# A change to a kernel

A Trainium2 kernel in Tile. Each change is traced through the code before it is run; then its result is given, and at the end why.

## The inputs

From the reference program:

~~~python
D_MODEL = 1024
BATCH = 1
SEQ = 1024
DEPTH = 1
GDN_HEAD_K = 128
GDN_HEAD_V = 128
GDN_HEADS = D_MODEL // GDN_HEAD_V
GDN_CONV = 4
GDN_CHUNK = 64
GDN_QK_DIM = GDN_HEADS * GDN_HEAD_K
GDN_V_DIM = GDN_HEADS * GDN_HEAD_V
GDN_CONV_DIM = 2 * GDN_QK_DIM + GDN_V_DIM
ATT_HEAD_DIM = 128
ATT_HEADS = D_MODEL // ATT_HEAD_DIM
ATT_KV_HEADS = 2
ATT_Q_DIM = ATT_HEADS * ATT_HEAD_DIM
ATT_KV_DIM = ATT_KV_HEADS * ATT_HEAD_DIM
IDX_HEADS = 8
IDX_DIM = 64
TOPK_MAX = 256
Q_BLOCK = 128
ROPE_THETA = 500000.0
ROPE_FRACTION = 4
D_FF = 4 * D_MODEL
EPS = 1e-6
IN_SPLITS = (GDN_CONV_DIM, GDN_V_DIM, GDN_HEADS, GDN_HEADS,
             ATT_Q_DIM, ATT_KV_DIM, ATT_KV_DIM,
             IDX_HEADS * IDX_DIM, IDX_DIM, IDX_HEADS,
             D_MODEL, D_MODEL)
IN_PROJ_DIM = (GDN_CONV_DIM + GDN_V_DIM + 2 * GDN_HEADS + ATT_Q_DIM + 2 * ATT_KV_DIM
               + IDX_HEADS * IDX_DIM + IDX_DIM + IDX_HEADS + 2 * D_MODEL)
kernel_name = "hybrid_gdn_dsa_gated_merge"
def setup_inputs(seed: int = 0) -> dict:
    key = jax.random.key(seed)
    ks = jax.random.split(key, 14)
    f32 = jnp.float32
    def gain(k, n):
        return 1.0 + 0.02 * jax.random.normal(k, (DEPTH, n), f32)
    x = jax.random.normal(ks[0], (BATCH, SEQ, D_MODEL), f32)
    norm_mix_g = gain(ks[1], D_MODEL)
    w_in = jax.random.normal(ks[2], (DEPTH, D_MODEL, IN_PROJ_DIM), f32) * D_MODEL ** -0.5
    conv_w = jax.random.normal(ks[3], (DEPTH, GDN_CONV, GDN_CONV_DIM), f32) * GDN_CONV ** -0.5
    a_log = jnp.log(jax.random.uniform(ks[4], (DEPTH, GDN_HEADS), f32, 1.0, 16.0))
    dt = jnp.exp(jax.random.uniform(ks[5], (DEPTH, GDN_HEADS), f32, math.log(1e-3), math.log(1e-1)))
    dt_bias = dt + jnp.log(-jnp.expm1(-dt))
    gdn_norm_g = gain(ks[6], GDN_HEAD_V)
    q_norm_g = gain(ks[7], ATT_HEAD_DIM)
    k_norm_g = gain(ks[8], ATT_HEAD_DIM)
    w_out = jax.random.normal(ks[9], (DEPTH, D_MODEL, D_MODEL), f32) * D_MODEL ** -0.5
    norm_mlp_g = gain(ks[10], D_MODEL)
    w_mlp_up = jax.random.normal(ks[11], (DEPTH, D_MODEL, D_FF), f32) * D_MODEL ** -0.5
    w_mlp_down = jax.random.normal(ks[12], (DEPTH, D_FF, D_MODEL), f32) * D_FF ** -0.5
    return {"x": x, "norm_mix_g": norm_mix_g, "w_in": w_in, "conv_w": conv_w,
            "a_log": a_log, "dt_bias": dt_bias, "gdn_norm_g": gdn_norm_g,
            "q_norm_g": q_norm_g, "k_norm_g": k_norm_g, "w_out": w_out,
            "norm_mlp_g": norm_mlp_g, "w_mlp_up": w_mlp_up, "w_mlp_down": w_mlp_down}
def setup_inputs(seed=0):
    import zlib
    import numpy as np
    out = dict(_drawn_inputs(seed))
    spreads = {}
    factors = {'norm_mix_g': 3.883,
     'gdn_norm_g': 8.0,
     'q_norm_g': 8.0,
     'k_norm_g': 8.0,
     'norm_mlp_g': 11.997}
    for name, (base, spread) in spreads.items():
        noise = np.random.default_rng([zlib.crc32(name.encode()), seed]).standard_normal(out[name].shape)
        drawn = base * np.exp(spread * noise) if base else spread * noise
        out[name] = __import__('jax').numpy.asarray(drawn.astype(out[name].dtype))
    for name, factor in factors.items():
        out[name] = (out[name] * factor).astype(out[name].dtype)
    return out
~~~

## The kernel

This version passes the check below. Parts that the changes do not touch are left out, as marked.

~~~python
import math
from contextlib import ExitStack
import numpy as np
import concourse.bass as bass
import concourse.tile as tile
from concourse import mybir
F32 = mybir.dt.float32
F32R = mybir.dt.float32r
BF16 = mybir.dt.bfloat16
F16 = mybir.dt.float16
I32 = mybir.dt.int32
AF = mybir.ActivationFunctionType
OP = mybir.AluOpType
AX = mybir.AxisListType
PSUM = bass.MemoryType.PSUM
DRAM = bass.MemoryType.DRAM
P = 128
S = 1024
D = 1024
NB = S // P
KT = D // P
HALF = 512
# ... lines 23 to 42 left out
def body(tc, a, out, dbg=None):
# ... lines 44 to 46 left out
    def pool(name, bufs=1, side=None, space=None):
        kw = {}
        if space is not None:
            kw["space"] = space
        elif side is not None:
            kw["side"] = side
        if space is not DRAM:
            kw["reuse_waits"] = "tile"
        es = ExitStack()
        p = es.enter_context(tc.tile_pool(name=name, bufs=bufs, **kw))
        return p, es
# ... lines 58 to 66 left out
    padl, padl_es = pool("padl", side="left")
    G.memset(padl.tile([P, 32], F32, name="padl"), 0.0)
    cst, cst_es = pool("cst", side="left")
    dr, dr_es = pool("dr", space=DRAM)
    htp, ht_es = pool("htp", side="left")
    mkp, mk_es = pool("mkp", side="left")
    scp, sc_es = pool("scp", side="left")
    w8, w8_es = pool("w8", side="right")
    ix, ix_es = pool("ix", side="right")
    pd, pd_es = pool("pd", bufs=2, space=PSUM)
# ... lines 77 to 79 left out
        return w8.tile(shape, dt, name=f"w{i}")
    wv = Weave(tc)
    V_, A_, G_, PE_, SY_ = (wv.engine(e, n) for e, n in ((V, "V"), (A, "A"), (G, "G"), (PE, "PE"), (SY, "SY")))
# ... lines 83 to 85 left out
        for _ in range(3):
# ... lines 87 to 105 left out
    nss, nms, nr = (cst.tile([P, NB], F32, name=n) for n in ("nss", "nms", "nr"))
# ... lines 107 to 133 left out
    def loads():
        SY_.dma_start(ident, a["c_ident"])
        after(("ident",))
        for half in range(2):
            if half == 0:
                ts = [ix.tile([P, NB, 256], F32, name="pj", bufs=2).rearrange("p a b -> p (a b)") for _ in range(2)]
# ... lines 140 to 166 left out
    def after(key):
        wv.add(0, later(wv.busy["SY"] + SY_LATENCY, key))
# ... lines 169 to 173 left out
        ps = pd.tile([P, 4, P], F32, name="dd")
# ... lines 175 to 177 left out
    def vectors():
        yield ("vrow",)
        pv = p1.tile([P, 4, P], F32, name="tp")
# ... lines 181 to 186 left out
    def norm1(half):
        bs = slice(half * 4, half * 4 + 4)
        for tb in range(4 * half, 4 * half + 4):
# ... lines 190 to 200 left out
        for tb in range(4 * half, 4 * half + 4):
# ... lines 202 to 220 left out
        V_.scalar_tensor_tensor(ht_lo[k][half], ps, g, ht_hi[k][half].bitcast(F32), op0=OP.mult, op1=OP.subtract)
# ... lines 222 to 248 left out
    def dense():
        jobs = [(0, 0), (1, 0), (0, 1), (1, 1), (1, 2)]
        jobs += [(u, t) for u in range(2, len(units)) for t in range(3 if u == 2 else 4)]
        for u, t2 in jobs:
# ... lines 253 to 255 left out
            if u == 0:
# ... lines 257 to 268 left out
                wv.add(1, drain(outs[u][:, t2 * HALF:(t2 + 1) * HALF], ps, ("half", t2)))
# ... lines 270 to 294 left out
            wv.add(1, drain(outs[u][:, 2 * t2:2 * t2 + 2, :], ps, ("pout", u, t2)))
            if t2 == outs[u].shape[1] // 2 - 1:
# ... lines 297 to 323 left out
    def misc_post():
        misc = outs[0]
        for half in range(2):
            yield ("half", half)
            ps = p1.tile([P, 4, P], F32, name="tp")
# ... lines 329 to 339 left out
        for o in (0, 64):
            A_.activation(khh[:, :, o:o + 64], mt[:, :, 16:80], AF.Copy)
            yield
            V_.tensor_tensor(kll[:, :, o:o + 64], mt[:, :, 16:80], khh[:, :, o:o + 64].bitcast(F32),
                             op=OP.subtract)
        yield
        for nm, src in (("ikh", khh), ("ikl", kll)):
            t = ix.tile([P, S], F32R, name=nm)
            for half in range(2):
                ps = p1.tile([P, 4, P], F32, name="tp")
# ... lines 350 to 364 left out
        V_.tensor_scalar(gu, gt, 1.0, None, op0=OP.add)
        V_.tensor_scalar(beta, beta, 1.0, None, op0=OP.add)
# ... lines 367 to 371 left out
        V_.tensor_tensor(gt, gt, gd, op=OP.subtract)
        V_.reciprocal(gu, gu)
        yield
        V_.tensor_tensor(gt, gt, gu, op=OP.mult)
        yield
        V_.tensor_tensor(gl_, gl_, gt, op=OP.add)
        yield
        V_.scalar_tensor_tensor(gl_, gx, 0.0, gl_, op0=OP.max, op1=OP.add)
# ... lines 380 to 383 left out
        pg = p1.tile([P, 4, P], F32, name="tp")
# ... lines 385 to 391 left out
        V_.tensor_tensor(c64(egd), pg[:, 1, :64], c64(gc), op=OP.subtract)
# ... lines 393 to 395 left out
        pg = p1.tile([P, 4, P], F32, name="tp")
# ... lines 397 to 403 left out
    def iq_post(u, out):
# ... lines 405 to 423 left out
        for qb in range(2, NB):
            n = (qb + 1) * P
            if qb % 2 == 0:
                yield
                qs = ix.tile([P, 2, 4, P], F32R, name="iqs", bufs=1)
                s_ = slice(qb - 2, qb)
                A_.activation(qs[:, :, :, 0:64], q[:, s_], AF.Copy)
                yield
                V_.tensor_tensor(qs[:, :, :, 64:128], q[:, s_], qs[:, :, :, 0:64].bitcast(F32), op=OP.subtract)
                yield
            ps = p1.tile([P, 4, P], F32, name="tp")
# ... lines 435 to 441 left out
            for i in range(4):
                pq = ps_.tile([P, S], F32, name="sq")
# ... lines 444 to 449 left out
                rl = ix.tile([P, S], F32, name="irl", bufs=2)
# ... lines 451 to 456 left out
    def proj_post(u, nm, t):
# ... lines 458 to 462 left out
        if nm != "av":
# ... lines 464 to 466 left out
            ss = ix.tile([P, NB, 2], F32, name="hss", bufs=2)
            for b in range(NB):
                yield "A"
                for hh in range(2):
                    junk = ix.tile([P, P], BF16, name="hj")
                    A_.activation(junk, v[:, b, hh, :], AF.Square, accum_out=ss[:, b, hh:hh + 1])
            yield
            sf = ss.rearrange("p b h -> p (b h)")
# ... lines 475 to 488 left out
    MK = dr.tile([NB, P, S], BF16, name="MK")
# ... lines 490 to 494 left out
    def search(cs, act):
# ... lines 496 to 498 left out
        for bit in range(31, -1, -1):
# ... lines 500 to 503 left out
            if act is None:
                for qb in range(2, 6):
                    yield "V"
                    junk = scp.tile([P, S], F16, name="tkeq")
# ... lines 508 to 510 left out
            else:
                yield "A"
                n = (act + 1) * P
                junk = scp.tile([P, S], F16, name="tkcm")
# ... lines 515 to 533 left out
        junk = scp.tile([P, S], F16, name="tkeq")
# ... lines 535 to 547 left out
        V_.tensor_tensor(ni, ni, ti, op=OP.bitwise_xor)
        yield
        V_.tensor_tensor(ni, ni, tm, op=OP.bitwise_and)
        yield
        V_.tensor_tensor(ti, ti, ni, op=OP.bitwise_xor)
        yield
        wv.done("search", act)
    def select():
# ... lines 556 to 559 left out
        for qb in range(2, NB):
            yield "V"
            junk = scp.tile([P, S], F16, name="tkeq")
# ... lines 563 to 566 left out
        for qb in range(2, NB):
            n = (qb + 1) * P
            th = thr[:, qb - 2:qb - 1]
            eq = scp.tile([P, S], F16, name="tkeq")
            cum = scp.tile([P, S], F16, name="tkcm")
            yield "V"
            V_.tensor_scalar(eq[:, :n], scores[qb], th, None, op0=OP.is_equal)
# ... lines 574 to 579 left out
            V_.scalar_tensor_tensor(eq[:, :n], scores[qb], th, cum[:, :n], op0=OP.is_gt, op1=OP.add)
# ... lines 581 to 584 left out
        for qb in range(2):
# ... lines 586 to 594 left out
    for half in range(2):
# ... lines 596 to 598 left out
    for c in ((slice(0, 4), None), (slice(4, 5), 6), (slice(5, 6), 7)):
        wv.add(8, search(*c))
    wv.add(8, select())
    M1 = [dr.tile([4, P, S], F32, name=f"M1_{g}") for g in range(2)]
    SG = [dr.tile([4, P, S], F32, name=f"SG_{g}") for g in range(2)]
# ... lines 604 to 606 left out
    st = [dict() for _ in range(H)]
# ... lines 608 to 615 left out
    def wtile(kind, u):
        i = {"r": (2, 3), "h": (6, 0), "l": (7, 4)}[kind][u % 2]
        return slot(i, [P, KT, P], F32 if kind == "r" else F32R)
# ... lines 619 to 623 left out
    def gweights():
# ... lines 625 to 627 left out
        for u in range(len(gunits)):
# ... lines 629 to 638 left out
            V_.tensor_tensor(lo, graws[u % 2], hi.bitcast(F32), op=OP.subtract)
# ... lines 640 to 644 left out
    def gdense():
        yield ("pdense", len(units) - 1)
        for u in range(len(gunits)):
# ... lines 648 to 651 left out
            for half in range(2):
# ... lines 653 to 656 left out
                for k in range(KT):
                    h_, l_ = hi[:, k, :], lo[:, k, :]
                    for l, r in ((h_, ht_hi[k][half]), (h_, ht_lo[k][half]), (l_, ht_hi[k][half])):
                        PE_.matmul(ps, l, r, start=n == 0, stop=n == 3 * KT - 1)
# ... lines 661 to 666 left out
    def gate(u):
        h, c = gunits[u]
        if c == "z":
            if h > 1:
                yield ("out", h - 2)
            zzs[h] = slot((1, 5)[h % 2], [P, S], F32)
        for half in range(2):
            hs = slice(half * HALF, (half + 1) * HALF)
            yield ("half", (u, half))
            yield 0.2
            th = tp.tile([P, HALF], F32, name="th", bufs=2)
            A_.activation(th, cus[u, half], AF.Tanh, scale=0.5)
            yield
            if c == "b":
                V_.tensor_scalar(th, th, 1.0, 0.5, op0=OP.add, op1=OP.mult)
                yield
                SY_.dma_start(SG[h // 4][h % 4][:, hs], th)
            else:
                V_.scalar_tensor_tensor(zzs[h][:, hs], th, 1.0, cus[u, half] if c == "z" else zzs[h][:, hs],
# ... lines 686 to 689 left out
    def conv(u):
# ... lines 691 to 696 left out
        cu = gq.tile([P, 3 + S], F32, name="cu", bufs=2)
        G_.memset(cu[:, 0:3], 0.0)
        for half in range(2):
# ... lines 700 to 711 left out
        o = (gq if c == "v" else gp).tile([P, S], F32, name={"k": "kt", "q": "qt", "v": "t4"}[c],
                                          bufs={"k": 3, "q": 2, "v": 1}[c])
        A_.activation(o, cu[:, 0:S], AF.Copy, scale=cw[0])
        for j in range(1, 4):
            yield
            yield "V"
            V_.scalar_tensor_tensor(o, cu[:, j:j + S], cw[j], o, op0=OP.mult, op1=OP.add)
        yield
        yield "A"
        A_.activation(cu[:, 0:S], o, AF.Tanh, scale=0.5)
        yield
        yield "V"
        V_.scalar_tensor_tensor(o, cu[:, 0:S], 1.0, o, op0=OP.add, op1=OP.mult)
# ... lines 725 to 728 left out
    def keys(h):
# ... lines 730 to 733 left out
        es = gp.tile([P, NB, P], F32, name="es", bufs=2)
# ... lines 735 to 737 left out
        SY_.dma_start(es, GC.rearrange("(b h o) p -> h o b p", h=H, o=1)[h].to_broadcast([P, NB, P]))
        dma = ("es", h)
        after(dma)
        for half in range(2):
            yield tt.ready
            ps, slot_ = tt.get()
# ... lines 744 to 753 left out
            tt.free(slot_)
        yield dma
        for b in range(NB):
            A_.activation(es[:, b, :], es[:, b, :], AF.Abs, bias=ngc[:, b, h:h + 1])
            if b % 2:
                yield
            if b % 4 == 3:
                A_.activation(es[:, b - 3:b + 1, :], es[:, b - 3:b + 1, :], AF.Exp, scale=-1.0)
# ... lines 762 to 772 left out
        V_.tensor_tensor(ck, rk, av, op=OP.mult)
        V_.tensor_scalar(av, av, 0.5, None, op0=OP.mult)
        yield
        V_.scalar_tensor_tensor(nb_, ck, -1.0, eg[:, :, h], op0=OP.mult, op1=OP.mult)
        for half in range(2):
            yield tt.ready
            ps, slot_ = tt.get()
# ... lines 780 to 783 left out
            for i in range(4):
                b = half * 4 + i
                V_.scalar_tensor_tensor(am[:, b, :], ps[:, i, :], ck[:, b:b + 1], es[:, b, :],
# ... lines 787 to 789 left out
            tt.free(slot_)
        for half in range(2):
            hs = slice(half * 4, half * 4 + 4)
            G_.affine_select(es[:, hs, :], es[:, hs, :], pattern=[[0, 4], [1, P]], compare_op=OP.is_ge,
                             fill=0.0, base=0, channel_multiplier=-1)
        yield
        st[h].update(kd=kd, aq=es, am=am, av=av, nb=nb_, um=um)
# ... lines 797 to 810 left out
        for j in range(31):
# ... lines 812 to 814 left out
            G_.tensor_tensor(sx[:, :w, j + 1:], sx[:, :w, j + 1:], stmp[:, :w, :m], op=OP.subtract)
# ... lines 816 to 826 left out
    def join(h):
# ... lines 828 to 835 left out
        ys = gq.tile([P, NB, 32], F32, name="ys", bufs=1)
        yp = pj_.tile([P, NB, 32], F32, name="jj")
        for p_ in range(2):
            lo_, hi_ = slice(64 * p_, 64 * p_ + 32), slice(64 * p_ + 32, 64 * p_ + 64)
# ... lines 840 to 843 left out
        for p_ in range(2):
            lo_ = slice(64 * p_, 64 * p_ + 32)
            A_.activation(ys[lo_], yp[lo_], AF.Copy)
        yield
        xp = pj_.tile([P, NB, 32], F32, name="jj")
        for p_ in range(2):
            lo_ = slice(64 * p_, 64 * p_ + 32)
            for b in range(NB):
                PE_.matmul(xp[lo_, b, :], t64[lo_, b, 0:32], ys[lo_, b, :], start=True, stop=True,
                           tile_position=(64 * p_, 64 * p_))
        for b in range(NB):
            PE_.matmul(xp[32:64, b, :], ys[0:32, b, :], t64[0:32, b, 0:32], start=True, stop=True,
                       tile_position=(0, 32))
        yield
        for p_ in range(2):
            lo_, hi_ = slice(64 * p_, 64 * p_ + 32), slice(64 * p_ + 32, 64 * p_ + 64)
# ... lines 860 to 878 left out
    def queries(h):
# ... lines 880 to 885 left out
        for half in range(2):
            hs = slice(half * 4, half * 4 + 4)
            yield tt.ready
            ps, slot_ = tt.get()
# ... lines 890 to 898 left out
            tt.free(slot_)
            yield tt.ready
            ps, slot_ = tt.get()
# ... lines 902 to 906 left out
            tt.free(slot_)
# ... lines 908 to 910 left out
    def values(h):
# ... lines 912 to 917 left out
        for half in range(2):
            yield tt.ready
            ps, slot_ = tt.get()
# ... lines 921 to 928 left out
            tt.free(slot_)
# ... lines 930 to 983 left out
    def output(h):
# ... lines 985 to 996 left out
        for half in range(2):
            yield tt.ready
            ps, slot_ = tt.get()
# ... lines 1000 to 1002 left out
            hs = slice(half * HALF, (half + 1) * HALF)
            V_.scalar_tensor_tensor(og[:, hs], ps.rearrange("p a b -> p (a b)"), g025, zzs[h][:, hs],
                                    op0=OP.mult, op1=OP.mult)
            tt.free(slot_)
# ... lines 1007 to 1012 left out
    wv.run(until=("stored", len(units) - 1))
    ps_es.close()
    p1_es.close()
    ix_es.close()
    tp, tp_es = pool("tp", side="right")
    gp, gp_es = pool("gp", side="right")
    gq, gq_es = pool("gq", side="right")
# ... lines 1020 to 1025 left out
    wv.run(until=("join", H - 1))
    wv.run(until=("masks",))
    for es in (gq_es, sc_es, mk_es):
        es.close()
    pB, pB_es = pool("pB", side="left")
    last = len(gunits) - 1
    kTh = [pB.tile([P, S], F32R, name=f"kTh{g}") for g in range(2)]
    kTl = [pB.tile([P, S], F32R, name=f"kTl{g}") for g in range(2)]
    vh = [pB.tile([P, NB, P], F32R, name="vh0"), None]
    vl = [pB.tile([P, NB, P], F32R, name="vl0"), None]
    ATT = [(qb, g) for qb in (7, 0, 6, 1, 5, 2, 3, 4) for g in range(2)]
    first = 1 - ATT[-1][0] // 4
    NA = len(ATT)
    xslot = (1, 5, 2, 3, 6, 7, 0, 4)
    x1, lds, woh, wol = {}, {}, {}, {}
    def kprep():
        for half in range(2):
            t = slot(1, [P, 4, 256], F32)
            SY_.dma_start(t, KD.rearrange("(b p) c -> p b c", p=P)[:, half * 4:half * 4 + 4, :])
            hs = slice(half * HALF, (half + 1) * HALF)
            yield
            for g in range(2):
                yield tt.ready
                ps, slot_ = tt.get()
# ... lines 1050 to 1055 left out
                V_.tensor_tensor(kTl[g][:, hs], pf, kTh[g][:, hs].bitcast(F32), op=OP.subtract)
                tt.free(slot_)
        wv.done("K")
        yield from vprep(0)
    def vprep(g):
# ... lines 1061 to 1066 left out
        G_.tensor_tensor(vl[g], t, vh[g].bitcast(F32), op=OP.subtract)
        yield
        wv.done("V", g)
    def loadq():
        for idx, (qb, g) in enumerate(ATT):
# ... lines 1072 to 1076 left out
            if g == 0:
                if idx > 3:
                    yield ("smax", idx - 3)
                mk = pB.tile([P, S], BF16, name="mk", bufs=2)
# ... lines 1081 to 1085 left out
    def loadm():
        for idx, (qb, g) in enumerate(ATT):
# ... lines 1088 to 1091 left out
            ts = slice(qb * P, (qb + 1) * P)
            for nm, src in (("sg", SG), ("m1", M1)):
                lds[nm, idx] = pA.tile([P, 4, P], F32, name=nm, bufs=2)
                SY_.dma_start(lds[nm, idx], src[g][:, :, ts].rearrange("h p c -> p h c"))
            yield
            wv.done("ml", idx)
    def loadx():
        for j in range(NB):
            yield ("wosplit", j)
            qb = ATT[2 * j][0]
            x1[qb] = slot(xslot[j], [P, D], F32)
            SY_.dma_start(x1[qb], x[qb * P:(qb + 1) * P, :])
            yield
            wv.done("x", qb)
    def wout_weights():
        free = [("V", 1), ("out", H - 1), ("w", last), ("w", last), ("dense", last - 1), ("dense", last - 1)]
        stage = []
        for k in range(KT):
# ... lines 1110 to 1112 left out
        for k in range(KT):
            wo_ = halves(hpair(f"hh{k}")), halves(hpair(f"hl{k}"))
            for c in range(2):
                cs = slice(c * HALF, (c + 1) * HALF)
# ... lines 1117 to 1119 left out
                (V_, G_)[c].tensor_tensor(wol[k, c], stage[k][:, cs], woh[k, c].bitcast(F32), op=OP.subtract)
            wv.done("wosplit", k)
    def score():
        npr = 0
        for idx, (qb, g) in enumerate(ATT):
            n = (qb + 1) * P
            yield ("ql", idx)
            yield ss.ready
            ps, slot_ = ss.get()
# ... lines 1129 to 1137 left out
            V_.tensor_tensor(qlo, ps, qh.bitcast(F32), op=OP.subtract)
            yield
            ss.free(slot_)
            for i in range(4):
                if npr >= 7:
                    yield ("pv", (npr - 7) // 4)
                pi = pA.tile([P, S], F32, name="pr", bufs=7)
                npr += 1
                mx = pA.tile([P, 2], F32, name="mx", bufs=8)
                cuts = [(c0, min(n, c0 + HALF)) for c0 in range(0, n, HALF)]
                for c, (c0, c1) in enumerate(cuts):
                    yield ss.ready
                    s_, slot_ = ss.get()
# ... lines 1151 to 1154 left out
                    wv.add(2, reduce(idx, i, c, slot_, s_, pi, mx, c0, c1, c == len(cuts) - 1))
                    yield 0.0
        wv.done("scored")
    def reduce(idx, i, c, slot_, s_, pi, mx, c0, c1, end):
        qb, g = ATT[idx]
        yield 0.2
        V_.tensor_tensor_reduce(out=pi[:, c0:c1], in0=s_[:, :c1 - c0], in1=lds["m", qb][:, c0:c1], op0=OP.add,
                                op1=OP.max, scale=P ** -0.5, scalar=LOW, accum_out=mx[:, c:c + 1])
        yield
        ss.free(slot_)
# ... lines 1165 to 1169 left out
        nm = pA.tile([P, 2], F32, name="nm", bufs=8)
# ... lines 1171 to 1184 left out
    def values_out():
        for idx, (qb, g) in enumerate(ATT):
# ... lines 1187 to 1193 left out
            for kb in range(qb + 2):
                if kb <= qb:
                    yield ptr.ready
                    ps, slot_ = ptr.get()
                    for i in range(4):
                        PE_.transpose(ps[:, i * P:(i + 1) * P], lds["p", idx, i][:, kb * P:(kb + 1) * P], ident)
                    wv.add(1, psplit(idx, kb, ps, slot_))
                    if kb == qb:
                        wv.done("pv", idx)
# ... lines 1203 to 1212 left out
    def psplit(idx, kb, pf, slot_):
        yield 0.2
        ph = pA.tile([P, HALF], F32R, name="ph", bufs=2)
        pl = pA.tile([P, HALF], F32R, name="pl", bufs=2)
        A_.activation(ph, pf, AF.Copy)
        yield
        V_.tensor_tensor(pl, pf, ph.bitcast(F32), op=OP.subtract)
        ptr.free(slot_)
# ... lines 1221 to 1223 left out
    def merge(idx, o_):
        yield ("ml", idx)
        yield 0.2
        t, m1 = lds["sg", idx], lds["m1", idx]
        V_.tensor_tensor(t, o_, t, op=OP.mult)
        yield
        wv.done("read", idx)
        G_.tensor_tensor(t, t, m1, op=OP.add)
# ... lines 1232 to 1239 stand in the diff
        lds["mm", idx] = mh, ml
        wv.done("merged", idx)
        yield
        wv.done("mm", idx)
    def wout():
        yield ("drained", last, 1)
        for idx, (qb, g) in enumerate(ATT):
            yield ("mm", idx)
            mh, ml = lds["mm", idx]
            if g == 0:
                if idx:
                    yield ("x1", ATT[idx - 1][0])
                pw = [pd.tile([P, HALF], F32, name="dd") for _ in range(2)]
            for j in range(4):
                k = 4 * g + j
                yield ("wosplit", k)
                for c in range(2):
                    for l, r in ((mh, woh), (mh, wol), (ml, woh)):
                        PE_.matmul(pw[c], l[:, j, :], r[k, c], start=k == 0 and l is mh and r is woh,
                                   stop=k == KT - 1 and l is ml)
# ... lines 1260 to 1263 left out
        wv.done("wout")
    def residual(qb, pw):
        yield ("x", qb)
        yield 0.2
        for c in range(2):
            cs = slice(c * HALF, (c + 1) * HALF)
            V_.tensor_tensor(x1[qb][:, cs], x1[qb][:, cs], pw[c], op=OP.add)
# ... lines 1271 to 1276 stand in the diff
        wv.done("ss", qb)
    h2h, h2l = {}, {}
    def norm_out(half, k, ps, ring, slot_):
        yield 0.2
        A_.activation(h2h[k, half], ps, AF.Copy)
        yield
        V_.tensor_tensor(h2l[k, half], ps, h2h[k, half].bitcast(F32), op=OP.subtract)
# ... lines 1284 to 1304 stand in the diff
                yield ring.ready
# ... lines 1306 to 1321 stand in the diff
    pT, pT_es = pool("pT", space=PSUM)
    ptr = Ring(pT, [P, HALF], "pt", 2)
    pO, pO_es = pool("pO", bufs=2, space=PSUM)
    vh[1] = pA.tile([P, NB, P], F32R, name="vh1")
    vl[1] = pA.tile([P, NB, P], F32R, name="vl1")
    wv.add(1, vprep(1))
    wv.add(4, score())
    wv.add(0, loadm())
    wv.add(0, loadx())
    wv.add(1, wout_weights())
    wv.add(3, values_out())
    wv.add(9, wout())
    wv.run(until=("scored",))
    wv.run(until=("smax", NA - 1))
    pB_es.close()
    h2p, h2_es = pool("h2", side="left")
    mq, mq_es = pool("mq", side="left")
    for j in range(4):
# ... lines 1340 to 1355 stand in the diff
    SEQ += [(q, p) for q in range(3, NP) for p in UP]
    NSEQ = len(SEQ)
    OS = (2, 10, 11, 12, 13)
    OR = len(OS)
    uraw, usum, uop = {}, {}, {}
    RS = lambda q: (8, 9) if q == 2 else ((6, 7) if q == 1 or q > 2 and q % 2 == 0 else (0, 1))
    def up_loads():
        for q in range(NP):
            if q == 1:
                yield ("mp",)
            if q > 2:
                yield ("rfree", q - 3 if q < 5 else q - 2)
            uraw[q] = [mslot(i, [P, 4, 2 * P]) for i in RS(q)]
# ... lines 1369 to 1371 left out
            wv.add(1, up_sums(q, wv.busy["SY"] + SY_LATENCY))
    ublock = lambda q, i, j: uraw[q][j][:, :, i * P:(i + 1) * P]
    def up_sums(q, t):
        yield t - wv.now
        for j in range(2):
            yield "A"
            for k in range(4):
                A_.activation(uraw[q][j][:, k, :], uraw[q][j][:, k, :], AF.Copy, scale=vecs[:, 104 + 4 * j + k:105 + 4 * j + k])
            yield
# ... lines 1381 to 1387 stand in the diff
        wv.done("s1", q)
        yield ("uop", q, "p1")
        yield "G"
        G_.tensor_tensor(a21, a11, a21, op=OP.subtract)
        yield
        wv.done("s3", q)
        yield "G"
        G_.tensor_tensor(a11, usum[q], a11, op=OP.subtract)
        yield
        wv.done("s2", q)
        yield ("uop", q, "p2")
        yield "G"
        G_.tensor_tensor(a12, a12, a11, op=OP.subtract)
        yield
        wv.done("s4", q)
    def up_ops():
        for n, (q, p) in enumerate(SEQ):
            if n == 1:
                yield ("mp",)
            if n >= OR:
                yield ("updone", n - OR)
            yield {"p1": ("raw", q, 0), "p2": ("raw", q, 1), "p6": ("s2", q), "p7": ("s3", q), "p4": ("raw", q, 1),
                   "p5": ("s1", q), "p3": ("s4", q)}[p]
            src = {"p1": (0, 0), "p2": (0, 1), "p6": (0, 0), "p4": (1, 1), "p7": (1, 0), "p3": (0, 1)}
            x_ = usum[q] if p == "p5" else ublock(q, *src[p])
            o = mslot(OS[n % OR], [P, 2, 4, P], F32R)
            yield "A"
            A_.activation(o[:, 0], x_, AF.Copy)
            uop[n] = o
            wv.add(1, up_low(q, p, x_, o, wv.t))
    def up_low(q, p, x_, o, t):
        yield t - wv.now
        yield "V"
        V_.tensor_tensor(o[:, 1], x_, o[:, 0].bitcast(F32), op=OP.subtract)
        yield
        wv.done("uop", q, p)
# ... lines 1424 to 1426 left out
    def norm2b():
        half = 1 - first
        for tb in range(4):
            yield ("ss", half * 4 + tb)
        bs = slice(half * 4, half * 4 + 4)
        V_.tensor_scalar(nms[:, bs], nss[:, bs], 1.0 / D, EPS, op0=OP.mult, op1=OP.add)
        yield
        yield from rsq_w(cst, nr[:, bs], nms[:, bs], 4, "n2")
        yield
        yt = [hpair(n, F32) for n in ("hh6", "hh7", "hl6", "hl7")]
        y12, y22 = ([yt[2 * c + i // 2][:, i % 2] for i in range(4)] for c in range(2))
        for i in range(4):
            tb = half * 4 + i
            o, src, r = y22[i], x1[tb][:, HALF:], nr[:, tb:tb + 1]
# ... lines 1441 to 1445 left out
        for i in range(4):
            tb = half * 4 + i
            o, src, r = y12[i], x1[tb][:, :HALF], nr[:, tb:tb + 1]
            if i % 2:
                A_.activation(o, src, AF.Copy, scale=r)
            else:
                V_.tensor_scalar(o, src, r, None, op0=OP.mult)
        yield
# ... lines 1454 to 1461 stand in the diff
            G_.tensor_tensor(t3[i], y22[i], y12[i], op=OP.subtract)
        wv.add(1, columns(2, t2))
        yield ("col", 2)
# ... lines 1465 to 1472 stand in the diff
        wv.add(1, columns(4, t4))
    places = {0: 0, 2: 2, 3: 4, 1: 6}
    def columns(m, rows):
        yield
        if m == 4:
            for k in range(4):
                t = slot(xslot[ATT2.index(4 * tok(1) + k)], [P, 2, HALF], F32R)
                comb[m, k] = t[:, 0], t[:, 1]
        for k in range(4):
            ring = (ss, ptr)[k % 2]
            yield ring.ready
            ps, slot_ = ring.get()
            for i in range(4):
                PE_.transpose(ps[:, i * P:(i + 1) * P], rows[i][:, k * P:(k + 1) * P], ident)
            if m < 4 and k % 2 == 0:
                th, tl = (hpair(f"{n}{places[m] + k // 2}") for n in ("hh", "hl"))
                for i in range(2):
                    comb[m, k + i] = th[:, i], tl[:, i]
            wv.add(1, rounded(m, k, ps, ring, slot_))
        wv.done("col", m)
    def rounded(m, k, ps, ring, slot_):
# ... lines 1494 to 1497 left out
        V_.tensor_tensor(lo, ps, hi.bitcast(F32), op=OP.subtract)
        ring.free(slot_)
        yield
        wv.done("T", m, k)
    def product(n):
# ... lines 1503 to 1505 left out
        ps = pd.tile([P, HALF], F32, name="dd") if n % 4 < 2 else pO.tile([P, HALF], F32, name="o")
        yield ("uop", q, p)
        o = uop[n]
        m = 0
        for k in range(4):
            if p in ("p1", "p2"):
                kk = k + 4 * (p == "p2")
                yield ("h2k", first, kk)
                bh, bl = h2h[kk, first], h2l[kk, first]
            else:
                t = {"p3": 0, "p6": 2, "p7": 3, "p5": 1, "p4": 4}[p]
                yield ("T", t, k)
                bh, bl = comb[t, k]
            for l, r in ((o[:, 0, k, :], bh), (o[:, 0, k, :], bl), (o[:, 1, k, :], bh)):
                PE_.matmul(ps, l, r, start=m == 0, stop=m == 11)
                m += 1
# ... lines 1522 to 1539 stand in the diff
            A_.activation(u, ps, AF.Copy)
        elif p == "p2":
            V_.tensor_tensor(c11, u, ps, op=OP.add)
        elif p == "p3":
            A_.activation(w, ps, AF.Copy)
        elif p == "p6":
            V_.tensor_tensor(u, u, ps, op=OP.add)
        elif p == "p7":
            V_.tensor_tensor(v, u, ps, op=OP.add)
        elif p == "p5":
            V_.tensor_tensor(u, u, ps, op=OP.subtract)
            yield
            V_.tensor_tensor(u, u, w, op=OP.add)
            V_.tensor_tensor(w, v, ps, op=OP.subtract)
# ... lines 1554 to 1558 left out
        for x_, o in {"p2": ((c11, (0, 0)),), "p5": ((u, (1, 0)), (w, (1, 1))), "p4": ((v, (0, 1)),)}.get(p, ()):
# ... lines 1560 to 1569 left out
    HD = [dr.tile([7, J, P, HALF], F32, name=f"HD{g}") for g, (_, J) in enumerate(GROUPS)]
# ... lines 1571 to 1575 left out
    def stored_hidden(q, out_):
        at = {(0, 0): 1, (0, 1): 2, (1, 0): 0, (1, 1): 3}
# ... lines 1578 to 1588 left out
        if not last_:
            yield ("rfree", 2)
            if q > 1:
                yield ("hst", q - 2)
            t = mslot(hset(q)[2], [P, 2, HALF])
            s3, s2_ = t[:, 0], t[:, 1]
            V_.tensor_tensor(s3, a00, a10, op=OP.subtract)
# ... lines 1596 to 1600 left out
            V_.tensor_tensor(s2_, a11, s3, op=OP.subtract)
# ... lines 1602 to 1604 left out
            V_.tensor_tensor(a01, s2_, a01, op=OP.subtract)
# ... lines 1606 to 1609 left out
        wv.done("hst", q)
# ... lines 1611 to 1615 left out
    SOPS = (("ha0", "la0"), ("ha1", "la1"), ("hh0", "hl0"), ("hh2", "hl2"))
    TOPS = (("ha2", "la2"), ("ha3", "la3"), ("hh1", "hl1"), ("hh3", "hl3"))
    UNITS = [(g, p, u) for g, (_, J) in enumerate(GROUPS) for p in range(7 if g < NG - 1 else 4) for u in range(J // 2)]
    LAST = {"h": 7, "hh0": 5, "hh1": 5, "hh2": 4, "hh3": 4, "hh4": 3, "hh5": 3, "hl4": 3, "hl5": 3, "hh6": 2, "hh7": 2,
            "hl6": 2, "hl7": 2, "ha0": 7, "ha1": 7, "ha2": 6, "ha3": 6}
    def freed(i):
# ... lines 1622 to 1626 left out
        for q in range(NP - 1, -1, -1):
            if i in RS(q) and q != 2:
                return ("rfree", q)
            if i in hset(q)[:2 if group(q) == NG - 1 else 3]:
                return ("hst", q)
    def place4(i, shape=[P, 2, HALF], dt=F32):
        if isinstance(i, int):
            return mslot(i, shape, dt)
        return (htp if i[0] == "h" and i[1] in "hl" else h2p).tile(shape, dt, name=i)
    def a_loads():
        for m, (g, p, u) in enumerate(UNITS):
# ... lines 1638 to 1642 left out
            araw[m] = mslot(AS[m % len(AS)], [P, 2, HALF])
            SY_.dma_start(araw[m], HD[g][p_, 2 * u:2 * u + 2].rearrange("j p c -> p j c"))
            after(("a", m))
    def down_loads():
        yield ("mp",)
        for g, (q0, J) in enumerate(GROUPS):
            for k, c in ((0, 0), (1, 0), (1, 1), (0, 1)) if g == 0 else ((1, 0), (0, 1), (0, 0), (1, 1)):
                for u in range(J // 2):
# ... lines 1651 to 1655 left out
                    after(("b", g, k, c, u))
    def split(kind, m, src, name):
        ring = {"s": SOPS, "t": TOPS}[kind]
        nm = ring[m % len(ring)]
        yield freed(nm[0]) if m < len(ring) else ("pdone", m - len(ring))
# ... lines 1661 to 1665 left out
        {"V": V_, "G": G_}[name].tensor_tensor(lo, src, hi.bitcast(F32), op=OP.subtract)
# ... lines 1667 to 1683 left out
    def down_sums(g):
        for m, o, x_, y, op, need in ((3, (0, 1), (1, 1), (0, 1), OP.subtract, None),
                                      (2, (0, 0), (0, 1), (0, 0), OP.add, 0),
                                      (4, (1, 0), (0, 0), (1, 0), OP.subtract, 1),
                                      (1, (0, 1), (1, 1), (0, 0), OP.subtract, 2)):
# ... lines 1689 to 1698 left out
    def banks(n):
        return [pd.tile([P, HALF], F32, name="dd") if i < 2 else pO.tile([P, HALF], F32, name="o") for i in range(4)]             if n % 2 else [(ptr, ss)[i // 2].get()[0] for i in range(4)]
    place = lambda t, c, tb: acc[t, tb][:, c * HALF:(c + 1) * HALF]
    def down(g):
# ... lines 1703 to 1707 left out
        for p, to in enumerate(PROD):
# ... lines 1709 to 1712 left out
            for u in range(U):
# ... lines 1714 to 1716 left out
                (sh, sl), (th, tl) = sop[m], top[m]
                for j in range(2):
                    for tb in range(4):
                        ts = slice(tb * P, (tb + 1) * P)
                        for i, (l, r) in enumerate(((sh, th), (sh, tl), (sl, th))):
                            PE_.matmul(ps[tb], l[:, j, ts], r[:, j, :], start=u == 0 and j == 0 and i == 0,
# ... lines 1723 to 1737 left out
    def unbasis():
# ... lines 1739 to 1742 left out
        for tb in range(4):
            for t, c in ((0, 1), (1, 0)):
                xt = place(t, c, tb)
                V_.tensor_tensor(xt, place(1, 1, tb), xt, op=OP.subtract)
# ... lines 1747 to 1751 left out
    def x_loads():
        for m in range(8):
# ... lines 1754 to 1757 left out
            xres[t, tb] = mslot(i, [P, D])
            SY_.dma_start(xres[t, tb], XD[q * P:(q + 1) * P, :])
            after(("xr", t, tb))
            yield
    def down_last():
        g = NG - 1
        for c in range(2):
            for t in range(2):
                n = 7 * g + 2 * c + t
                for tb in range(4):
# ... lines 1768 to 1770 left out
                    ts = slice(tb * P, (tb + 1) * P)
                    m = 0
                    for k in range(2):
# ... lines 1774 to 1776 left out
                        (sh, sl), (th, tl) = sop[sm], top[tm]
                        for j in range(2):
                            for l, r in ((sh, th), (sh, tl), (sl, th)):
                                PE_.matmul(ps[tb], l[:, j, ts], r[:, j, :], start=m == 0, stop=m == 11)
# ... lines 1781 to 1787 left out
        V_.tensor_tensor(xt, xt, ps, op=OP.add)
# ... lines 1789 to 1791 left out
    def mlp():
        yield ("wout",)
        for n in range(NSEQ):
            yield from product(n)
        for g in range(NG - 1):
            yield from down(g)
        yield from down_last()
    ATT2 = [ATT[2 * j][0] for j in range(NB)]
# ... lines 1800 to 1810 stand in the diff
    wv.add(2, unbasis())
    wv.add(2, x_loads())
    wv.add(1, a_loads())
    wv.add(1, hidden_ops())
    wv.add(0, down_loads())
    wv.add(5, down_ops())
# ... lines 1817 to 1823 stand in the diff
    def __init__(self, tc):
        self.tc, self.now, self.idle, self.t = tc, 0.0, 0.0, 0.0
        self.busy, self.last, self.ev, self.chains = {}, {}, {}, []
        self.shared, self.port = False, []
    def engine(self, eng, name):
        return _Ordered(self, eng, name)
    def add(self, prio, gen):
        self.chains.append([prio, len(self.chains), gen, self.now, None, self.now])
    def done(self, *key):
        self.ev[key] = self.now
# ... lines 1834 to 1853 left out
    def run(self, until=None):
        while self.chains and (until is None or until not in self.ev):
            best, soon = None, None
            for c in self.chains:
                if isinstance(c[4], tuple):
                    if c[4] not in self.ev:
                        continue
                    c[3] = max(c[3], self.ev[c[4]])
                    c[4] = None
                elif callable(c[4]):
                    if not c[4]():
                        continue
                    c[3] = max(c[3], self.now)
                elif c[4] is not None:
                    c[3] = max(c[3], self.busy.get(c[4], 0.0))
                    c[4] = None
                if c[3] <= self.now + 1e-6:
                    if best is None or c[:2] < best[:2]:
                        best = c
                elif soon is None or c[3] < soon:
                    soon = c[3]
            if best is None:
                assert soon is not None, [c[4] for c in self.chains]
                self.idle += soon - self.now
                self.now = soon
                continue
            self.t, best[4] = self.now, None
            y = next(best[2], "end")
            if y == "end":
                self.chains = [c for c in self.chains if c is not best]
            elif y is None:
                best[3] = self.t
            elif isinstance(y, float):
                best[3] = max(self.now + y, self.now)
            else:
                best[3] = self.now
                best[4] = y
class Ring:
    def __init__(self, pool, shape, name, bufs):
        self.pool, self.shape, self.name, self.bufs, self.n, self.freed = pool, shape, name, bufs, 0, set()
    def ready(self):
        return self.n < self.bufs or self.n - self.bufs in self.freed
    def get(self):
        self.n += 1
        return self.pool.tile(self.shape, F32, name=self.name, bufs=self.bufs), self.n - 1
    def free(self, i):
        self.freed.add(i)
class _Ordered:
    def __init__(self, wv, eng, name):
        self.wv, self.eng, self.name = wv, eng, name
    def port(self, op, args, kw):
        if self.name == "G":
            return op != "memset"
        ins = [t for t in args[1:] if hasattr(t, "shape")] + [kw[k] for k in ("in0", "in1") if k in kw]
        if op in ("tensor_tensor", "scalar_tensor_tensor", "tensor_tensor_reduce"):
            return sum(t.space != PSUM for t in ins if t.shape[1:] != (1,)) > 1
        return op in ("tensor_scalar", "tensor_copy") and ins[0].space != PSUM and "accum_out" not in kw
    def __getattr__(self, op):
        f = getattr(self.eng, op)
        name, wv = self.name, self.wv
        def call(*args, **kw):
# ... lines 1915 to 1917 left out
            for d in o.shape[1:]:
# ... lines 1919 to 1926 left out
            if name == "SY":
                return wv.issue(name, ins, max(0.5, n * o.shape[0] / 9e4), SY_LATENCY)
# ... lines 1929 to 1936 left out
def constants():
# ... lines 1938 to 1942 left out
    fa = [float.fromhex(s) for s in (
        "0x1.0p+0", "0x1.c2ef76p-2", "0x1.8d275ep-3", "0x1.5dc95ap-4", "0x1.341190p-5", "0x1.0f5386p-6",
        "0x1.ddee9cp-8", "0x1.a4ee40p-9", "0x1.72ba44p-10", "0x1.46831ap-11", "0x1.1f91f0p-12",
        "0x1.fa8b84p-14", "0x1.be2188p-15", "0x1.88ec22p-16", "0x1.5a0f4ep-17", "0x1.30c94ep-18")]
    def table(f):
        ang = np.arange(S, dtype=np.float32)[:, None] * np.array(f, np.float32)[None, :]
# ... lines 1949 to 1961 left out
def kernel(**inputs):
# ... lines 1963 to 1968 left out
    for n, v in host.items():
        v = np.ascontiguousarray(v)
        arrays[f"in_{n}_dram"] = v
        aps[n] = nc.dram_tensor(f"in_{n}_dram", v.shape, mybir.dt.from_np(v.dtype), kind="ExternalInput").ap()
    o = nc.dram_tensor("out_0_dram", (1, S, D), F32, kind="ExternalOutput").ap()
# ... lines 1974 to 1977 left out
~~~

## The check

Each version is built for the chip and then run in the instruction-level simulator with its race detector on. The run must end, and the outputs must be finite and agree with the reference within bounds. A version can fail by a data race, a semaphore race, a deadlock, NaN or inf, wrong values, a read of memory that it has not written, or a refusal by the build. The simulator fills memory that was never written with NaN and refuses most reads of bytes that still belong to an earlier tile. Tile gives a tile its slot at its first write; tiles of one tag take their slots in the order in which the code first writes them, while other ready work may be reordered; a deadlock over slots is found when the kernel is built. The race detector takes semaphore waits and drains, with what follows from them, as order. Queue order serves between TensorE's matmuls and transposes, except in the row-tile case below; on another engine it does not order a compute instruction's write after an earlier compute instruction's read, whatever the distance. It also counts as data races, when nothing orders them, two engines on one PSUM bank and 32-partition quadrant, reads included; two matmuls from different row tiles of one tiling mode into one bank and quadrant; and two Pool instructions in which different Q7 cores both read or both write the same 16 partitions, the cores being counted from each operand's start partition. A wait on an engine's compute instruction covers its earlier compute instructions. Most reads of SBUF or PSUM bytes last written under another tensor's name are refused, padding included.

## Change 1, to the kernel above

~~~diff
--- before.py
+++ after.py
@@ -1232,8 +1232,8 @@
         yield
         if idx > 1:
             yield ("wo", idx - 2)
-        mh = pA.tile([P, 4, P], F32R, name="mh", bufs=2)
-        ml = pA.tile([P, 4, P], F32R, name="ml", bufs=2)
+        mm = pM.tile([P, 2, 4, P], F32R, name=f"m{17 + idx % 2}")
+        mh, ml = mm[:, 0], mm[:, 1]
         A_.activation(mh, t, AF.Copy)
         yield
         G_.tensor_tensor(ml, t, mh.bitcast(F32), op=OP.subtract)
@@ -1271,6 +1271,7 @@
         yield
         wv.done("x1", qb)
         SY_.dma_start(XD[qb * P:(qb + 1) * P, :], x1[qb])
+        after(("xd", qb))
         junk = tp.tile([P, D], BF16, name="th", bufs=2)
         A_.activation(junk, x1[qb], AF.Square, accum_out=nss[:, qb:qb + 1])
         yield
@@ -1284,21 +1285,20 @@
         ring.free(slot_)
         yield
         wv.done("h2k", half, k)
-    def norm2(half, ytiles):
+    def norm2():
         for tb in range(4):
-            yield ("ss", half * 4 + tb)
-        bs = slice(half * 4, half * 4 + 4)
+            yield ("ss", first * 4 + tb)
+        bs = slice(first * 4, first * 4 + 4)
         V_.tensor_scalar(nms[:, bs], nss[:, bs], 1.0 / D, EPS, op0=OP.mult, op1=OP.add)
         yield
         yield from rsq_w(cst, nr[:, bs], nms[:, bs], 4, "n2")
         yield
+        for tb in range(4):
+            yield ("xd", first * 4 + tb)
         for c in range(2):
-            if c:
-                yield ("pv", NA - 1)
-            ys = ytiles(c)
+            ys = [x1[first * 4 + i][:, c * HALF:(c + 1) * HALF] for i in range(4)]
             for i in range(4):
-                tb = half * 4 + i
-                V_.tensor_scalar(ys[i], x1[tb][:, c * HALF:(c + 1) * HALF], nr[:, tb:tb + 1], None, op0=OP.mult)
+                V_.tensor_scalar(ys[i], ys[i], nr[:, first * 4 + i:first * 4 + i + 1], None, op0=OP.mult)
             yield
             for k in range(4 * c, 4 * c + 4):
                 ring = (ss, ptr)[k % 2]
@@ -1306,16 +1306,14 @@
                 ps, slot_ = ring.get()
                 for i in range(4):
                     PE_.transpose(ps[:, i * P:(i + 1) * P], ys[i][:, (k % 4) * P:(k % 4 + 1) * P], ident)
-                wv.add(1, norm_out(half, k, ps, ring, slot_))
-        for k in range(KT):
-            yield ("h2k", half, k)
-        wv.done("h2", half)
+                wv.add(1, norm_out(first, k, ps, ring, slot_))
     wv.add(1, kprep())
     wv.add(0, loadq())
     wv.run(until=("out", H - 1))
     wv.run(until=("V", 0))
     for es in (pj_es, po_es, pc_es, pt_es, gp_es):
         es.close()
+    pM, pM_es = pool("pM", side="right")
     pA, pA_es = pool("pA", side="right")
     pS, pS_es = pool("pS", space=PSUM)
     ss = Ring(pS, [P, HALF], "s", 2)
@@ -1340,16 +1338,13 @@
         th, tl = (h2p.tile([P, 2, HALF], F32R, name=f"{n}{j}") for n in ("ha", "la"))
         for i in range(2):
             h2h[2 * j + i, first], h2l[2 * j + i, first] = th[:, i, :], tl[:, i, :]
-    def y_first(c):
-        ts = [pA.tile([P, S], F32, name="pr", bufs=7) for _ in range(2)]
-        return [t[:, o:o + HALF] for t in ts for o in (0, HALF)]
     wv.run(until=("pv", NA - 2))
-    wv.add(2, norm2(first, y_first))
+    wv.add(2, norm2())
     NP = FF // (2 * P)
     tok = lambda t: t ^ first
     mp = None
     def mslot(i, shape, dt=F32):
-        return (mq if i < 3 else mp).tile(shape, dt, name=f"m{i}")
+        return (mq if i < 3 else pM if i > 16 else mp).tile(shape, dt, name=f"m{i}")
     UP = ("p1", "p2", "p3", "p6", "p7", "p5", "p4")
     SEQ = [(q, p) for q in range(3) for p in UP[:2]]
     SEQ += [(q, p) for p in UP[2:] for q in range(3)]
@@ -1381,7 +1376,7 @@
             wv.done("raw", q, j)
         yield ("mp",)
         a11, a12, a21, a22 = (ublock(q, i, j) for i in range(2) for j in range(2))
-        usum[q] = mp.tile([P, 4, P], F32, name="x2" if q == 2 else f"x{q % 2}")
+        usum[q] = mslot(15, [P, 2, 4, P])[:, 0] if q == 2 else tp.tile([P, 4, P], F32, name="th", bufs=2)
         yield "G"
         G_.tensor_tensor(usum[q], a21, a22, op=OP.add)
         yield
@@ -1454,8 +1449,7 @@
         part = lambda h, c: [x1[4 * h + i][:, c * HALF:(c + 1) * HALF] for i in range(4)]
         t1, t4, t3, t2 = part(first, 0), part(first, 1), part(half, 0), part(half, 1)
         for i in range(4):
-            r = nr[:, 4 * first + i:4 * first + i + 1]
-            V_.scalar_tensor_tensor(t1[i], t1[i], r, y12[i], op0=OP.mult, op1=OP.subtract)
+            V_.tensor_tensor(t1[i], t1[i], y12[i], op=OP.subtract)
         yield
         for i in range(4):
             V_.tensor_tensor(t2[i], y22[i], t1[i], op=OP.add)
@@ -1465,8 +1459,7 @@
         wv.add(1, columns(3, t3))
         yield "V"
         for i in range(4):
-            r = nr[:, 4 * first + i:4 * first + i + 1]
-            V_.scalar_tensor_tensor(t4[i], t4[i], r, t2[i], op0=OP.mult, op1=OP.subtract)
+            V_.tensor_tensor(t4[i], t4[i], t2[i], op=OP.subtract)
         yield ("col", 3)
         wv.add(1, columns(1, t1))
         yield ("col", 1)
@@ -1522,18 +1515,20 @@
                 yield 0.0
         wv.done("updone", n)
         wv.add(2, evacuated(n, q, p, ps))
-    hset = lambda q: ((3, 14), (4, 17), (5, 18))[q % 3] + (8 + q % 2,)
+    hset = lambda q: ((3, 4, 5, 15)[q % 4], (14, 17, 18)[q % 3], 8 + q % 2)
     hid = {}
     def evacuated(i, q, p, ps):
         yield ("mp",)
         yield 0.2
         if p == "p1":
             if q > 2:
-                yield ("hst", q - 3)
+                yield ("hst", q - 4) if q > 3 else ("uop", 2, "p5")
             hid[q] = [mslot(hset(q)[0], [P, 2, HALF])]
         else:
             yield ("ev", q, UP[UP.index(p) - 1])
         if p == "p3":
+            if q > 2:
+                yield ("hst", q - 3)
             hid[q].append(mslot(hset(q)[1], [P, 2, HALF]))
         (u, c11), (v, w) = (tuple(hid[q][j][:, i] for i in range(2)) if len(hid[q]) > j else (None, None) for j in range(2))
         if p == "p1":
@@ -1800,11 +1795,9 @@
     wv.add(0, up_loads())
     wv.add(1, up_ops())
     wv.add(9, mlp())
-    wv.run(until=("wout",))
-    wv.run(until=("ss", ATT[-1][0]))
-    wv.run(until=("h2", first))
+    wv.run(until=("pv", NA - 1))
+    wv.run(until=("mm", NA - 1))
     pA_es.close()
-    tp_es.close()
     mp, mp_es = pool("mp", side="right")
     wv.done("mp")
     wv.add(1, norm2b())
@@ -1817,7 +1810,7 @@
     for g in range(NG - 1):
         wv.add(4, down_sums(g))
     wv.run()
-    for es in (pO_es, pT_es, pS_es, pd_es, mp_es, w8_es, mq_es, h2_es, ht_es, dr_es, cst_es, padl_es):
+    for es in (pO_es, pT_es, pS_es, pd_es, mp_es, pM_es, tp_es, w8_es, mq_es, h2_es, ht_es, dr_es, cst_es, padl_es):
         es.close()
 SY_LATENCY = 2.5
 class Weave:
~~~

### Trace

1. Hunks in order.
 - `merge`: `mh`, `ml` become halves of one `pM` tile, tag `m17` or `m18`.
 - `residual`: `after(("xd", qb))` follows the XD store.
 - `norm2`: scales `x1[first*4+i]` in place, waits on `xd`, and drops the `("pv", NA-1)` wait and the `h2` event.
 - `pM` is opened on the right, under `pA`. `y_first` goes, and `mslot` sends 17 and 18 to `pM`.
 - `usum`: `q == 2` uses `m15`; other q use `tp` tag `th`, bufs 2.
 - `norm2b`: `t1` and `t4` lose their `r` factor.
 - `hset` and the waits in `evacuated` change.
 - The run conditions become `("pv", NA-1)` and `("mm", NA-1)`, `tp` stays open, and the closing list grows.

2. Does `mm` carry the right bytes? The tile [P,2,4,P] F32R is 4096 bytes per partition. `mm[:, 0]` is [P,4,P], so `l[:, j, :]` in `wout` is [P,P] as before. A writes half 0, G writes half 1, PE reads both. At idx 0 the tag is `m17`, at 1 `m18`, at 2 `m17` again after `("wo", 0)`, and at 15 `m18` after `("wo", 13)`. The old `mh` and `ml` held two buffers of 2048 bytes each, 8 KiB in all; `pM` holds 8 KiB. No growth there.

3. Is the pool stack legal? The right side holds `w8`, `tp`, then `gp` closed, `pM`, `pA`. `pA` closes and `mp` opens above `pM`. The end closes `mp`, `pM`, `tp`, `w8`, which is last in, first out.

4. Space with `tp` kept: `mp` gives up `x0`, `x1`, `x2` (2 KiB each) and tags 17 and 18 (8 KiB). `pM` takes 8 KiB. `th` takes 2 × 2048 bytes, since [P,HALF] F32, [P,D] BF16 and [P,4,P] F32 are all 2048. If `m15` existed already, the printed sum falls by 2 KiB; if it did not, it grows by 2 KiB. Other tags stand in unseen lines, so the total cannot be formed.

5. Can `pA` close at `mm` of idx 15? `wv.done("mm", idx)` follows the G write of `ml`, the last read of `t`. `ml 15` implies every `sg` and `m1` load is emitted. `psplit` and the PV matmuls of idx 15 precede its merge through `o_`. `wout` now reads only `pM` and the `woh`/`wol` tiles, and the `residual` junk lies in `tp`. Nothing printed touches `pA` later.

6. Is the in-place scaling consistent? `first = 1 - 4 // 4 = 0`, so `norm2` handles blocks 0 to 3. Each `x1` block is stored to XD before the scale, and Tile tracks that write after read besides `xd`. `norm2b` then uses already scaled values: `t1 = y11 - y12` and `t4 = y21 - t2`. This matches the old multiply by `r` then subtract. Operands are SBUF F32 on VectorE, which is legal.

7. May `norm2b` overwrite `t1` before `norm2` scaled or transposed it? The `h2` event that separated them is gone, and `norm2b` waits only for `ss` of blocks 4 to 7. Block 4 is the last of `ATT`, two `wout` groups after block 3: each group is 4·2·3 = 24 matmuls of 512 columns, roughly 5 µs warm. `norm2` starts at `ss 3`, does the root, waits for a store (latency 2.5) and transposes. `norm2b` repeats the root and eight scales before touching `t1`. The order comes from the Weave clock, with several µs of margin. The same margin keeps the two `rsq_w(..., "n2")` calls apart.

8. `hset`: q=0,1,2,3,4 take first slots 3,4,5,15,3 and second slots 14,17,18,14,17. q=3 `p1` waits `("uop", 2, "p5")`, after the last read of `usum[2]` in `m15`; that is n=17, while q=3 `p1` is n=21. q=4 waits `hst 0`. At `p3`, q=3 waits `hst 0`, the former user of 14. q=15 takes 15 after `hst 11`, and 14 after `hst 12`. The conditional yields one tuple, as meant. `freed` reads `hset(q)[:2...]`, so it follows the new map; its first lines are not printed.

9. `m17` for q=1 `p3` is emitted after `("wout",)`, because `mlp` yields on it before any product. The `mm` tiles are all read by then.

10. Tag `th` remains: `usum[0]` and `usum[1]` against the `junk` of late residuals. The old conditions ran `ss 4` before `mp`; now `mp` comes at `mm 15`, before `wout 15` must be emitted. Suppose both sums are first written before junk of block 4. That junk waits for `usum[0]` or `usum[1]`. They are last read at `p5` (n=15, 16), which waits on `updone` of n=10, 11, `p6`. `p6` needs `("T", 2, k)` from `norm2b`, which needs `ss 4`, the junk itself. That would be a cycle over slots.

11. Which comes first? `usum[0]` may be written right after `mp`, since its loads preceded it. `usum[1]` waits for `mp`, then two DMAs of 128·1024/9e4 ≈ 1.46 each, 2.5 latency, and eight A scales of 256 elements near 0.43: about 9 µs, plus A contention. Junk 4 needs the rest of `wout 14`, `wout 15` (5 µs) and two V adds: 7 µs when `wout 14` ran during the merge of idx 15, over 12 µs when it did not.

12. With junk 4 before `usum[1]`, only one slot is held by `usum[0]`. Junk 4 takes the other and frees it, and `usum[1]` takes the freed one. That order builds. `merge` of idx 15 is a chain of V, G, A and G work, in which PE has time for `wout 14`. PE transposes of `norm2` at priority 2 can push `wout` at priority 9 later, but they start only after the root and `xd`. The clock's PE costs are left out, so the printed lines do not decide the order.

13. Weighing: values, stack order, slot maps and in-place scaling close. The riskiest new access is the first write of `usum[1]` in `th`, closed in the likely order by `if q == 1: yield ("mp",)`, whose loads delay it past the last junk. Should that delay fall short, the build would find a slot deadlock. The forecast is a narrow pass.

Verdict before the run: it passes the check (chance of passing: 58 in 100).

### Result

The version deadlocked.

~~~text
DeadlockException: Deadlock detected!
Tile th_13597 (needed by I-13598, InstActivation from kernel.py::1908) is waiting for a slot of tag 'th' (without tag= or offset=, a tile's tag is its name) of pool 'tp' (bufs=2); all of that tag's slots are held by th_13438, th_13537.
If the tiles on a line above must be live at the same time, raise bufs= for their tag or give some of them another tag.
  line 1967, in kernel: with tile.TileContext(nc, schedule_with_timeline_sim=True) as tc:
~~~

## Trying a fix

Step 10 found this cycle: `th_13597`, first written by an activation, is likely the last residual's `junk`; `th_13438` and `th_13537` are likely `usum[0]` and `usum[1]`. Steps 11 and 7 both trusted the clock, so both `th` sums and `norm2b` get explicit waits.

~~~diff
--- before.py
+++ after.py
@@ -1376,4 +1376,6 @@
             wv.done("raw", q, j)
         yield ("mp",)
+        if q < 2:
+            yield ("ss", ATT[-1][0])
         a11, a12, a21, a22 = (ublock(q, i, j) for i in range(2) for j in range(2))
         usum[q] = mslot(15, [P, 2, 4, P])[:, 0] if q == 2 else tp.tile([P, 4, P], F32, name="th", bufs=2)
@@ -1422,4 +1424,5 @@
     def norm2b():
         half = 1 - first
+        yield ("h2k", first, KT - 1)
         for tb in range(4):
             yield ("ss", half * 4 + tb)
~~~

`("ss", 4)` follows the last `junk`, so no junk can queue behind a long-lived sum; no residual waits for a sum. `("h2k", first, 7)` comes after all `norm2` scales and transposes, so `norm2b` cannot overwrite them. No bytes are added. What remains is a second fault that the build had not reached: a slot cycle in the new `hset` map. A pass is likelier than not. Chance of passing: 75 in 100.

The patched version passed the check.

The run confirms that, with every late `junk` ahead of both sums, the build orders the program and the outputs agree. The fault is cured; the patched version was not run on a chip. The `ss` wait is the cure: `norm2b` already waited for `ss` of block 4 before its first operation, so its new `h2k` wait could not change the order of the last `junk` and the sums. The check met no second fault in the space of `mp` or in the `hset` map, so the sentence that one remains does not hold. `usum[0]` and `usum[1]` give up the chance to precede the last residual, and holding back only `usum[1]` was not tried. The `h2k` wait in `norm2b` answers step 7's margin; no run tested it alone, so its need is not proven.

## Why change 1 failed

The rule, from the check's statement of slots and Tile's release after all accessors: tiles of one tag are first written in code order, and a slot returns only after its tile's last access. A tile must therefore not find every slot of its tag held by tiles whose last accesses depend on it. Before the change the sums had tags `x0`, `x1` in `mp`, and `tp` closed only after the last `ss`.

On a chip. The build stops while the instructions are being ordered, so no program exists and nothing reaches a chip.

The trace in hindsight. Step 11's own second case, over 12 µs against about 9, already put the junk last, and step 12 said "the printed lines do not decide the order". Step 13 still called the loads' delay a closing line, though `if q == 1: yield ("mp",)` orders nothing against `("ss", 4)`.

The printed code showed the exposure. `residual` takes its sums from `wout`, added at priority 9, while `up_sums` runs at priority 1, and `run` picks the lower number first. The removed `wv.run(until=("ss", ATT[-1][0]))` was the event that put the last junk first. Step 10 named that loss. A shared tag with a cyclic hold and no event between its users should have outweighed a few estimated microseconds.

Step 7 likewise closed the `t1` overwrite on a time margin. The patched version puts an event there, but the failing run stopped in the build and does not show whether the margin would have held.

To carry over. When a change moves a long-lived tile onto a tag that short-lived tiles share, and removes a run condition that finished those earlier tiles first, look for an event that orders the first writes; an estimated time margin does not close a slot cycle.
